# A change to a kernel

A Trainium2 kernel in Tile. Each change is traced through the code before it is run; then its result is given, and at the end why.

## The inputs

From the reference program:

~~~python
D_MODEL = 1024
BATCH = 1
SEQ = 256
DEPTH = 2
CHUNK = 64
N_MEM = 256
D_MIX = D_MODEL
D_GLA = D_MIX // 2
D_SGU = D_MIX - D_GLA
GLA_HEADS = 4
D_QK = D_GLA // 2
GLA_DK = D_QK // GLA_HEADS
GLA_DV = D_GLA // GLA_HEADS
GATE_RANK = 16
GATE_TEMP = 16.0
SGU_GROUPS = 4
SGU_BLOCK = 128
SGU_CH = D_SGU // SGU_GROUPS
XATTN_HEADS = 4
XATTN_DH = D_MODEL // XATTN_HEADS
N_EXPERTS = 16
N_EXPERT_GROUPS = 4
EXPERTS_PER_GROUP = N_EXPERTS // N_EXPERT_GROUPS
TOP_K = 2
D_EXPERT = D_MODEL // 2
DN_ALPHA = (2.0 * DEPTH) ** 0.25
DN_BETA = (8.0 * DEPTH) ** -0.25
LN_EPS = 1e-5
RMS_EPS = 1e-6
D_IN = 2 * D_QK + 2 * D_GLA + GATE_RANK + 2 * D_SGU
N_EVEN = (DEPTH + 1) // 2
N_ODD = DEPTH // 2
HEAD_DIM = 64
NEG = -1e30
BIG = 1e30
NORM_EPS = 1e-6
N_BUCKETS = 32
MAX_DISTANCE = 1024
N_BIAS_HEADS = 8
NSA_HEADS = 8
NSA_KV_HEADS = 2
NSA_GROUP = NSA_HEADS // NSA_KV_HEADS
CMP_LEN = 32
CMP_STRIDE = 16
CMP_HIDDEN = 256
SLC_BLOCK = 64
SLC_TOPN = 16
NSA_WINDOW = 512
NSA_QBLOCK = 128
def setup_inputs(seed=0):
    out = dict(first_inputs(seed))
    for name, value in second_inputs(seed + 1).items():
        if name != "x":
            out[name + "_2"] = value
    return out
def setup_inputs(seed=0):
    import zlib
    import numpy as np
    out = dict(_drawn_inputs(seed))
    spreads = {}
    factors = {'final_norm_2': 2.877,
     'norm_mix_2': 3.256,
     'nsa_pos_k_2': 8.0,
     'mla_q_norm_2': 6.135,
     'mla_kv_norm_2': 6.065,
     'swa_sinks_2': 8.0}
    for name, (base, spread) in spreads.items():
        noise = np.random.default_rng([zlib.crc32(name.encode()), seed]).standard_normal(out[name].shape)
        drawn = base * np.exp(spread * noise) if base else spread * noise
        out[name] = jnp.asarray(drawn.astype(out[name].dtype))
    for name, factor in factors.items():
        out[name] = (out[name] * factor).astype(out[name].dtype)
    return out
~~~

## The kernel

This version passes the check below. Parts that the changes do not touch are left out, as marked.

~~~python
import math
from contextlib import ExitStack
import numpy as np
import concourse.bass as bass
import concourse.tile as tile
from concourse import mybir
from concourse._compat import with_exitstack
FT = mybir.dt.float32
FR = mybir.dt.float32r
BF = mybir.dt.bfloat16
I32 = mybir.dt.int32
AF = mybir.ActivationFunctionType
OP = mybir.AluOpType
AX = mybir.AxisListType
PSUM = bass.MemoryType.PSUM
T = 256
D = 1024
NK = D // 128
E = 16
# ... lines 20 to 51 left out
def kernel_body(ctx: ExitStack, tc: tile.TileContext, a: dict, out: bass.AP, stop=None, skip=0):
    nc = tc.nc
    V, S, G, PE, SP = nc.vector, nc.scalar, nc.gpsimd, nc.tensor, nc.sync
# ... lines 55 to 61 left out
    def b4(name, shape, dt=FT):
        return act.tile(list(shape), dt, name=name, tag="b4", bufs=4)
    def t2(name, shape, dt=FT):
        return act.tile(list(shape), dt, name=name, tag="t2", bufs=6)
    def t1(name, shape, dt=FT):
        return act.tile(list(shape), dt, name=name, tag="t1", bufs=6)
    def tiny(name, shape, dt=FT):
        return act.tile(list(shape), dt, name=name, tag="tiny", bufs=12)
    def acc(name, shape=(128, 512)):
        return psum.tile(list(shape), FT, name=name, tag="acc", bufs=4)
    def wk(name, shape=(128, 512)):
        return psum.tile(list(shape), FT, name=name, tag="wk", bufs=3)
    def ov(name, shape=(128, 512)):
        return psum.tile(list(shape), FT, name=name, tag="ov", bufs=1)
# ... lines 76 to 105 left out
                w = act.tile([128, 2, 512], FR, name="wp", tag="wp", bufs=5)
# ... lines 107 to 111 left out
        eng.tensor_tensor(lo, src, hi.bitcast(FT), op=OP.subtract)
# ... lines 113 to 122 left out
    def affine(dst, src, scale, bias, eng=None):
# ... lines 124 to 148 left out
    ident = ctile([128, 128], name="ident")
    V.tensor_scalar(ident, jp, 0.0, None, op0=OP.is_equal)
    identr = ctile([128, 128], FR, name="identr")
    V.tensor_copy(identr, ident)
    after = ctile([128, 128], name="after")
    V.tensor_scalar(after, jp, 0.0, None, op0=OP.is_lt)
    V.memset(after[64:128, 0:64], 0.0)
    before = ctile([128, 128], BF, name="before")
    V.tensor_scalar(before, jp, 0.0, None, op0=OP.is_gt)
    flip = ctile([128, 128], name="flip")
    G.iota(flip, pattern=[[1, 128]], base=-127, channel_multiplier=1, allow_small_or_imprecise_dtypes=True)
    V.tensor_scalar(flip, flip, 0.0, None, op0=OP.is_equal)
# ... lines 161 to 172 left out
    slots = ctile([128, 2, 64], name="slots")
    G.iota(slots, pattern=[[0, 2], [1, 64]], base=1, channel_multiplier=0,
           allow_small_or_imprecise_dtypes=True)
    tokid = ctile([128, 1], name="tokid")
    G.iota(tokid, pattern=[[0, 1]], base=0, channel_multiplier=1, allow_small_or_imprecise_dtypes=True)
    zerob = ctile([128, 128], BF, name="zerob")
# ... lines 179 to 190 left out
        for tt in range(2):
# ... lines 192 to 195 left out
        V.tensor_scalar(csn, csn, 1.0, None, op0=OP.add)
        V.reciprocal(csn, csn)
        V.tensor_tensor(cs, csn, col("c", 0, 8), op=OP.mult)
    def tables():
# ... lines 200 to 203 left out
        S.dma_start(rb, bass.AP(tensor=a["rbias"].tensor, offset=a["rbias"].offset, ap=[[0, 128], [E, 2], [1, E]]))
        oh = act.tile([33, 512], FT, name="onehot", tag="t2", bufs=6)
# ... lines 206 to 210 left out
        for n, w in zip(("w_router", "router_w"), raw):
            wr.append(ctile([128, NK, 2 * E], FR, name=n))
            split(wr[-1][:, :, 0:E], wr[-1][:, :, E:2 * E], w)
        vp = wk("vp", (128, 512))
        PE.matmul(vp[0:8, :], tb, oh, start=True, stop=True)
        vr = act.tile([8, 512], FT, name="vr", tag="t2", bufs=6)
        cp(vr, vp[0:8, :])
        S.dma_start(vd, vr)
    def rsqrt(v, n, pre, eps, name="rs"):
        m = tiny(name + "m", [128, n])
        V.tensor_scalar(m, v, pre, eps, op0=OP.mult, op1=OP.add)
        y = tiny(name, [128, n])
        V.tensor_scalar(y.bitcast(I32), m.bitcast(I32), 1, None, op0=OP.arith_shift_right)
        V.tensor_scalar(y.bitcast(I32), y.bitcast(I32), -1.0, 1597463007.0, op0=OP.mult, op1=OP.add)
        V.tensor_scalar(m, m, -0.5, None, op0=OP.mult)
        h = tiny(name + "h", [128, n])
        for _ in range(3):
# ... lines 228 to 235 left out
    def to_T(dst, zs, g, b):
        for q in range(4):
            p = acc("tp", (128, 2, T))
            t = t2("xf", [128, 2, T])
            for j in range(2):
                f = 2 * q + j
                for tt in range(2):
                    PE.transpose(p[:, j, tt * 128:(tt + 1) * 128], zs[tt][:, f * 128:(f + 1) * 128], ident)
# ... lines 244 to 247 left out
    def row_bcast(vec, name):
        t = act.tile([128, D], FT, name=name, tag="b4", bufs=4)
        for q in range(2):
            p = wk("bc", (128, 4, 128))
            for j in range(4):
                PE.transpose(p[:, j, :], vec[:, 4 * q + j:4 * q + j + 1].to_broadcast([128, 128]), ident)
# ... lines 254 to 256 left out
        for tt in range(2):
            SP.dma_start(out[0, tt * 128:(tt + 1) * 128, :], tiles[tt])
    def normalise(x, z, scale, bias, eng):
        for q in range(2):
            s = slice(q * 512, (q + 1) * 512)
            if eng == "S":
                S.activation(z[:, s], x[:, s], AF.Identity, bias=0.0 if bias is None else bias, scale=scale)
            elif bias is None:
                V.tensor_scalar(z[:, s], x[:, s], scale, None, op0=OP.mult)
            else:
                V.tensor_scalar(z[:, s], x[:, s], scale, bias, op0=OP.mult, op1=OP.add)
    def ln_norm(hps, alpha, resid):
        zs = []
        mv = tiny("mv", [128, 2, 2])
        for tt in range(2):
            z = act.tile([128, D], FT, name="z", tag="z", bufs=4)
            st = tiny("st", [128, 2, 6])
            for q in range(2):
                s = slice(q * 512, (q + 1) * 512)
# ... lines 276 to 280 left out
        nb = tiny("nb", [128, 2])
        V.scalar_tensor_tensor(nb, mv[:, :, 0], -1.0, rs, op0=OP.mult, op1=OP.mult)
        for tt in range(2):
# ... lines 284 to 294 left out
    def token_major(zs, l, i, eng=G):
        nonlocal xk
        rows = []
        for j in range(2):
            t = act.tile([128, D], FT, name="lnrow", tag="b4", bufs=4)
            src = a["ln_rows"]
            S.dma_start(t, bass.AP(tensor=src.tensor, offset=src.offset + ((3 * l + i) * 2 + j) * D, ap=[[0, 128], [1, D]]))
            rows.append(t)
        xk = []
        for tt in range(2):
            t = act.tile([128, D], FT, name="xtok", tag="xtok", bufs=2)
# ... lines 306 to 308 left out
    def three(out, lhs, rhs, first, last, **kw):
        for i, (x, y) in enumerate(((0, 0), (0, 1), (1, 0))):
            PE.matmul(out, lhs[x], rhs[y], start=first and i == 0, stop=last and i == 2, **kw)
    def out_proj(o, name, *idx):
        h = [[acc("h") for _ in range(2)] for _ in range(2)]
        for q in range(2):
            for k, wh, wl in cut(name, *idx, cuts=CUT512, i=q):
                for tt in range(2):
                    ts = slice(tt * 128, (tt + 1) * 128)
                    three(h[tt][q], (o[0][:, k, ts], o[1][:, k, ts]), (wh, wl), k == 0, k == NK - 1)
        return h
    def lane(name, shape=(128, 512)):
        turn[2] += 1
        return (wk if turn[2] % 4 else ov)(name, shape)
    def proj_T(w, blocks, src, emit, bank=lane):
        ps = [bank("pj", (128, 2, T)) for _ in range(0, len(blocks), 2)]
        for k, wh, wl in w:
            for j, c in enumerate(blocks):
                cs_ = slice(c, c + 128)
                three(ps[j // 2][:, j % 2, :], (wh[:, cs_], wl[:, cs_]), (src[0][:, k, :], src[1][:, k, :]),
                      k == 0 and j % 2 == 0, k == NK - 1, skip_group_check=True)
        for i, p in enumerate(ps):
            n = min(2, len(blocks) - 2 * i)
            emit(2 * i, n, p[:, :n, :])
    def to(dst, scale=None):
        def emit(j, n, p):
            if scale is None:
                cp(dst[:, j:j + n, :], p)
            else:
                S.activation(dst[:, j:j + n, :], p, AF.Copy, scale=scale)
        return emit
    def proj(w, c0, c1, src, name="pr", bank=lane):
        ps = [bank(name) for _ in range(2)]
        for k, wh, wl in w:
            for tt in range(2):
                ts = slice(tt * 128, (tt + 1) * 128)
                three(ps[tt][:, :c1 - c0], (src[0][:, k, ts], src[1][:, k, ts]), (wh[:, c0:c1], wl[:, c0:c1]),
                      k == 0, k == NK - 1)
        return ps
    def select_top2(p, weigh, name):
        n = 2 * E
        cmp = t1("cmp", [128, 2 * E * 4])
        eq = t1("eq", [128, 2 * E * 4])
        pe = p.rearrange("p t (g e) -> p (t g) e", e=4)
        a0 = pe[:, :, :, None].to_broadcast([128, 8, 4, 4])
        a1 = pe[:, :, None, :].to_broadcast([128, 8, 4, 4])
        c4 = cmp.rearrange("p (g e f) -> p g e f", e=4, f=4)
        e4 = eq.rearrange("p (g e f) -> p g e f", e=4, f=4)
        lo = lower4[:, None, :, :].to_broadcast([128, 8, 4, 4])
        V.tensor_tensor(c4, a1, a0, op=OP.is_gt)
        V.tensor_tensor(e4, a1, a0, op=OP.is_equal)
        V.tensor_tensor(e4, e4, lo, op=OP.mult)
        V.tensor_tensor(c4, c4, e4, op=OP.add)
        rank = tiny("rank", [128, n])
        V.tensor_reduce(rank, cmp.rearrange("p (g f) -> p g f", f=4), axis=AX.X, op=OP.add)
        sel = tiny("sel", [128, n])
        V.tensor_scalar(sel, rank, 2.0, None, op0=OP.is_lt)
        pf = p.rearrange("p t e -> p (t e)")
        sp = tiny("spv", [128, n])
        V.tensor_tensor(sp, sel, pf, op=OP.mult)
        gs = tiny("gs", [128, 8])
        V.tensor_reduce(gs, sp.rearrange("p (g f) -> p g f", f=4), axis=AX.X, op=OP.add)
        g3 = gs.rearrange("p (t g) -> p t g", g=4)
        b0 = g3[:, :, :, None].to_broadcast([128, 2, 4, 4])
        b1 = g3[:, :, None, :].to_broadcast([128, 2, 4, 4])
        gc = tiny("gc", [128, 32])
        ge = tiny("ge", [128, 32])
        gc4 = gc.rearrange("p (t g f) -> p t g f", g=4, f=4)
        ge4 = ge.rearrange("p (t g f) -> p t g f", g=4, f=4)
        lo2 = lower4[:, None, :, :].to_broadcast([128, 2, 4, 4])
        V.tensor_tensor(gc4, b1, b0, op=OP.is_gt)
        V.tensor_tensor(ge4, b1, b0, op=OP.is_equal)
        V.tensor_tensor(ge4, ge4, lo2, op=OP.mult)
        V.tensor_tensor(gc4, gc4, ge4, op=OP.add)
        gr = tiny("gr", [128, 8])
        V.tensor_reduce(gr, gc.rearrange("p (g f) -> p g f", f=4), axis=AX.X, op=OP.add)
        V.tensor_scalar(gr, gr, 1.0, None, op0=OP.is_lt)
        m = tiny("m", [128, 2, E])
        V.tensor_tensor(m.rearrange("p t (g e) -> p (t g) e", e=4), sel.rearrange("p (g e) -> p g e", e=4),
                        gr[:, :, None].to_broadcast([128, 8, 4]), op=OP.mult)
        gate = act.tile([128, 2, E], FT, name="gate", tag="gate", bufs=1)
        V.tensor_tensor(gate, m, weigh, op=OP.mult)
        sm = tiny("gsum", [128, 2])
        V.tensor_reduce(sm, gate, axis=AX.X, op=OP.add)
        V.reciprocal(sm, sm)
        V.tensor_tensor(gate, gate, sm[:, :, None].to_broadcast([128, 2, E]), op=OP.mult)
        return m, gate
    def moe(second, zs, hT, g, b, names, l, between=lambda: None):
        zh, zl = pair("yz", (128, 2, D))
        for tt in range(2):
            V.tensor_copy(zh[:, tt, :], zs[tt])
            G.tensor_tensor(zl[:, tt, :], zs[tt], zh[:, tt, :].bitcast(FT), op=OP.subtract)
        lt = wk("lt", (2 * E, T))
        for k in range(NK):
            for i in range(2):
                PE.matmul(lt, wr[int(second)][:, k, :], hT[i][:, k, :], start=k == 0 and i == 0,
                          stop=k == NK - 1 and i == 1)
        lts = t1("lts", [2 * E, T])
        V.tensor_copy(lts, lt)
        lg = wk("lg", (128, 2, E))
        for tt in range(2):
            PE.matmul(lg[:, tt, :], lts[:, tt * 128:(tt + 1) * 128], twice, start=True, stop=True)
        between()
        p = tiny("prob", [128, 2, E])
        if second:
            aff = tiny("aff", [128, 2, E])
            S.activation(aff, lg, AF.Exp, scale=-1.0)
            V.tensor_scalar(aff, aff, 1.0, None, op0=OP.add)
            V.reciprocal(aff, aff)
            V.tensor_tensor(p, aff, rb[:, 1:2, :].to_broadcast([128, 2, E]), op=OP.add)
            m, gate = select_top2(p, aff, "b")
        else:
            V.tensor_tensor(p, lg, rb[:, 0:1, :].to_broadcast([128, 2, E]), op=OP.add)
            mx = tiny("mx", [128, 2])
            V.tensor_reduce(mx, p, axis=AX.X, op=OP.max)
            V.tensor_tensor(p, p, mx[:, :, None].to_broadcast([128, 2, E]), op=OP.subtract)
# ... lines 425 to 427 left out
            V.tensor_tensor(p, p, mx[:, :, None].to_broadcast([128, 2, E]), op=OP.mult)
            m, gate = select_top2(p, p, "a")
        mb = act.tile([128, 2, E], BF, name="mb", tag="mb", bufs=1)
        V.tensor_copy(mb, m)
        pp = wk("pos", (128, 3, E))
# ... lines 433 to 437 left out
        posm = act.tile([128, 2, E], FT, name="posm", tag="posm", bufs=1)
        V.scalar_tensor_tensor(posm, pp[:, 0:2, :], 1.0, m, op0=OP.add, op1=OP.mult)
        cnt = act.tile([1, E], I32, name="cnt", tag="cnt", bufs=2)
        V.tensor_copy(cnt, pp[0:1, 2, :])
        y = [[acc("y") for _ in range(2)] for _ in range(2)]
        for tt in range(2):
            for c in range(2):
                PE.matmul(y[tt][c], zerob, zerob[:, None, :].to_broadcast([128, 4, 128]), start=True, stop=False, skip_group_check=True)
        def choose(e0, n, pos):
            sel = t2("sel", [128, 2, n * 64], FR)
            for tt in range(2):
                V.tensor_tensor(sel[:, tt, :].rearrange("p (e s) -> p e s", e=n),
                                slots[:, 0:1, :].to_broadcast([128, n, 64]),
                                pos[:, tt, e0:e0 + n, None].to_broadcast([128, n, 64]), op=OP.is_equal)
            return sel
        def gather(sel, xg, w, f0, bank):
            per = 512 // w
            ps = bank("xg", (128, per, w))
            for j in range(per):
                fs = slice((f0 + j) * 128, (f0 + j + 1) * 128)
                for i, z in enumerate((zh, zh, zl, zl)):
                    PE.matmul(ps[:, j, :], z[:, i % 2, fs], sel[:, i % 2, :], start=i == 0, stop=i == 3)
            turn[0] += 1
# ... lines 461 to 546 stand in the diff
            return act.tile([128, NK, 256], FT, name="xg", tag="xh" if i % 2 else "xl", bufs=1)
        xg = slots_of(0)
        for f0 in (0, 2):
            gather(sel, xg, 256, f0, wk)
# ... lines 551 to 557 stand in the diff
            ws = (expert(names[0], l, e), expert(names[1], l, e), expert(names[2], l, e, n=D))
            if i == 2 and e + 2 < E:
                nsel = choose(e + 2, 4, posm)
                nxg = slots_of(e // 4 + 1)
# ... lines 562 to 582 stand in the diff
        wa2 = act.tile([17, 256], FT, name="wa2", tag="wa2", bufs=1)
        S.dma_start(wa2, a["w_a2"][:, l])
        wsT = act.tile([128, 4, 128], FT, name="wsT", tag="wsT", bufs=1)
        S.dma_start(wsT, a["w_s"][:, l])
        V.memset(wsT[64:128, :, 0:64], 0.0)
        tm = t2("tm", [128, 4, 128])
        S.dma_start(tm.rearrange("p a b -> p (a b)"),
                    bass.AP(tensor=a["b_s"].tensor, offset=a["b_s"].offset + 512 * l, ap=[[0, 128], [1, 512]]))
        rw = acc("rw", (128, 4, 128))
        PE.matmul(rw.rearrange("p a b -> p (a b)"), onesf, wsT.rearrange("p g t -> p (g t)"),
                  start=True, stop=True)
        for gi in range(4):
            V.scalar_tensor_tensor(tm[:, gi, :], rw[:, gi, :], col(f"sgu_b{l}", gi), tm[:, gi, :],
                                   op0=OP.mult, op1=OP.add)
        yT = pair("y")
        def wi(i):
            return cut("w_in", l, cuts=IN_CUTS, i=i)
        kt = t2("kt", [128, 2, 256])
        at_ = t1("at", [128, 2, 16])
        for tt, p in enumerate(proj(wi(0), 0, 272, xT, "kp")):
            V.tensor_copy(at_[:, tt, :], p[:, 256:272])
            V.tensor_copy(kt[:, tt, :], p[:, :256])
        pa = acc("pal", (16, T))
        for tt in range(2):
            PE.transpose(pa[:, tt * 128:(tt + 1) * 128], at_[:, tt, :], ident)
        al = t1("al", [17, T])
# ... lines 609 to 611 left out
        for tt in range(2):
            PE.matmul(zp[:, tt, :], al[:, tt * 128:(tt + 1) * 128], wa2, start=True, stop=True)
        lg = t2("lgz", [128, 2, 256])
        S.activation(lg, zp, AF.Abs)
        S.activation(lg, lg, AF.Exp, scale=-1.0)
        S.activation(lg, lg, AF.Ln, bias=1.0)
        V.scalar_tensor_tensor(lg, zp, 0.0, lg, op0=OP.min, op1=OP.subtract)
        qT = t2("qT", [128, 2, T])
        proj_T(wi(1), (0, 128), xT, to(qT, 0.125))
        dp, db = acc("dp", (128, 2, 256)), acc("db", (128, 2, 4))
        for tt in range(2):
# ... lines 623 to 626 left out
        ex = t2("ex", [128, 2, 256])
        S.activation(ex, dp, AF.Exp, scale=1.0 / 16)
        eb = tiny("eb", [128, 2, 2, 2])
        S.activation(eb.rearrange("p t j c -> p t (j c)"), db, AF.Exp, scale=1.0 / 16)
        V.tensor_tensor(ex, kt, ex, op=OP.mult)
        kd = ex
        vt = b4("vt", [128, 2, 512])
        for tt, p in enumerate(proj(wi(2), 0, 512, xT, "vp")):
# ... lines 635 to 637 left out
        for c in range(4):
# ... lines 639 to 644 left out
            sn = t1("state", [128, 2, 128])
# ... lines 646 to 652 left out
            if c == 0:
                op = [acc("o", (128, 2, 2, 128)) for _ in range(2)]
# ... lines 655 to 662 left out
        vs = [t2("vs", [128, 4, 128]) for _ in range(2)]
        st6 = t1("st6", [128, 8, 6])
        mv = tiny("mv4", [128, 8, 2])
        for tt in range(2):
# ... lines 667 to 672 left out
        for tt in range(2):
            for gi in range(4):
                i = 4 * tt + gi
                V.tensor_scalar(vs[tt][:, gi, :], vs[tt][:, gi, :], mv[:, i, 0:1], rs[:, i:i + 1],
                                op0=OP.subtract, op1=OP.mult)
        rp = proj(wi(4), 0, 512, xT, "rp")
        for tt in range(2):
            mp = wk("mp", (128, 4, 128))
            for gi in range(4):
                PE.matmul(mp[:, gi, :], vs[tt][:, gi, :], wsT[:, gi, :], start=True, stop=True)
# ... lines 683 to 685 left out
        ss = tiny("ss", [128, 8])
        for tt in range(2):
            sq = t1("sq", [128, 128])
# ... lines 689 to 691 left out
        V.tensor_scalar(rs, rs, 0.5, None, op0=OP.mult)
        for tt in range(2):
            sr = t2("sr", [128, 512])
            S.activation(sr, rp[tt], AF.Tanh, scale=0.5)
            V.scalar_tensor_tensor(sr, sr, 1.0, rp[tt], op0=OP.add, op1=OP.mult)
            yg = t2("yg", [128, 4, 128])
# ... lines 698 to 700 left out
            tp = acc("ytp", (128, 4, 128))
            for h in range(4):
                PE.transpose(tp[:, h, :], yg[:, h, :], ident)
            for h in range(4):
                V.tensor_scalar(yg[:, h, :], tp[:, h, :], col(f"gla_g{l}", h), None, op0=OP.mult)
            ts = slice(tt * 128, (tt + 1) * 128)
# ... lines 707 to 710 left out
        for tt in range(2):
            ts = slice(tt * 128, (tt + 1) * 128)
# ... lines 713 to 721 left out
    def memory():
        memT = b8("memh", dt=FR), b8("meml", dt=FR)
        load_pair(*memT, a["memT"])
        return memT
    def mem_kv(l, kT=None):
# ... lines 727 to 730 left out
        vm = b8("vm", (128, 2, D))
# ... lines 732 to 740 left out
        fill()
        for q in range(2):
            for tt, p in enumerate(proj(cut("wv_x", l, cuts=CUT512, i=q), 0, 512, memT, "vmp")):
                cp(vm[:, tt, q * 512:(q + 1) * 512], p)
        return kT, vm
    def xattn(l, kT, vm):
        qT = []
        oT = pair("yx")
        def scores(h):
            ps = wk("s", (128, 2, T))
            for tt in range(2):
                for j in range(2):
                    PE.matmul(ps[:, tt, :], qT[2 * h + j][:, tt * 128:(tt + 1) * 128], kT[:, 2 * h + j, :],
                              start=j == 0, stop=j == 1)
            mx = tiny("mxx", [128, 2])
            V.tensor_reduce(mx, ps, axis=AX.X, op=OP.max)
            V.tensor_scalar(mx, mx, -1.0 / 16, None, op0=OP.mult)
            p = t2("p", [128, 2, T])
            sm = tiny("smx", [128, 2])
            for tt in range(2):
                S.activation(p[:, tt, :], ps[:, tt, :], AF.Exp, bias=mx[:, tt:tt + 1], scale=1.0 / 16,
# ... lines 762 to 766 left out
        def values(h, p):
            tp = wk("pt", (128, 2, T))
            for mt in range(2):
                for tt in range(2):
                    PE.transpose(tp[:, mt, tt * 128:(tt + 1) * 128], p[:, tt, mt * 128:(mt + 1) * 128], ident)
            pT = t2("pT", [128, 2, T])
            cp(pT, tp)
            po = wk("po", (128, 2, T))
# ... lines 775 to 779 left out
        ps = []
        for q in range(2):
# ... lines 782 to 784 left out
            ps += [scores(2 * q), scores(2 * q + 1)]
        for h in range(4):
            values(h, ps[h])
# ... lines 788 to 791 left out
    def ada_cut(l, n, pe):
        p = None
        if pe:
            p = ov("ap", (128, 128))
        else:
            s = act.tile([128, 512], FT, name="as", tag="as", bufs=1)
        for k0, t in units("ada_w", l, chunk=n * CW):
            for i in range(t.shape[1]):
                k = k0 + i
                ck = cs[:, k:k + 1]
                if pe:
                    for c in range(4):
                        PE.matmul(p[c * 32:(c + 1) * 32, :], ck.to_broadcast([128, 32]), t[:, i, c * 128:(c + 1) * 128],
                                  start=k == 0, stop=k == NK - 1)
# ... lines 806 to 809 left out
        if not pe:
            yield
            p = ov("ap", (128, 128))
# ... lines 813 to 817 left out
        p = ov("at", (128, 128))
        PE.transpose(p, r, ident)
# ... lines 820 to 826 left out
    def fill(n=1, pe=False):
        for _ in range(n):
            advance()
            while pe and cuts_open:
                advance()
            g = ada_cut(*cuts_left.pop(0), pe)
            next(g)
            cuts_open.append(g)
# ... lines 835 to 848 left out
        for tt in range(2):
# ... lines 850 to 859 left out
        for tt in range(2):
# ... lines 861 to 866 left out
        for tt in range(2):
# ... lines 868 to 892 left out
        S.dma_start(tabs, bass.AP(tensor=a["tabs"].tensor, offset=a["tabs"].offset, ap=[[0, 128], [33, 8], [1, 33]]))
# ... lines 894 to 897 left out
        for tt in range(2):
# ... lines 899 to 912 left out
    class Attend:
# ... lines 914 to 916 left out
        def scores(self):
# ... lines 918 to 921 left out
            for i, h in enumerate(heads):
                ps = wk("as")
# ... lines 924 to 947 left out
        def values(self):
            ss, sm = self.ss, self.sm
            for i, h in enumerate(self.heads):
                for tt, cs_ in PART:
                    V.tensor_scalar(ss[:, i, cs_], ss[:, i, cs_], sm[:, i, tt:tt + 1], None, op0=OP.mult)
                tp = wk("atp", (128, 3, 128))
# ... lines 954 to 956 left out
                pT = t2("apT", [128, 384])
                cp(pT, tp.rearrange("p a b -> p (a b)"))
                o = self.po(h)
                PE.matmul(o, self.vfun(h, 0), pT[:, 0:256], start=self.start, stop=False, skip_group_check=True)
                PE.matmul(o[:, 128:256], self.vfun(h, 1), pT[:, 256:384], start=False, stop=self.stop,
                          skip_group_check=True)
# ... lines 963 to 971 left out
    def half(t, h, *rest):
        s = (h % 2) * 64
        return t[(slice(s, s + 64),) + rest]
    def dup_copy(dst, ps):
        for kv in range(2):
            for c in range(2):
                cp(dst[c * 64:c * 64 + 64, kv, :], ps[kv * 64:kv * 64 + 64, :])
    def even_mixer(hT, vd):
        bc = act.tile([128, 2, 8, 15], FT, name="bc", tag="t1", bufs=6)
        bias = hankel(vd, bc)
        posk = act.tile([128, 2, 2, 16], FT, name="pos", tag="pos", bufs=1)
        S.dma_start(posk, a["nsa_pos"])
        cw2 = act.tile([128, 2, 2, 64], FT, name="cw2", tag="wsT", bufs=1)
# ... lines 985 to 988 left out
        win = [t2("win", [128, 16, 32]) for _ in range(2)]
        for w in win:
            V.memset(w[:, :, 30:32], 0.0)
        ksd, kwd = t2("ksd", [128, 2, T]), t2("kwd", [128, 2, T])
        def emit(j, n, p):
            for m in range(2):
# ... lines 995 to 997 left out
                for kv in range(2):
                    for par in range(2):
                        base = p[kv * 64:kv * 64 + 64, m, par:par + 1]
                        src = bass.AP(tensor=base.tensor, offset=base.offset,
                                      ap=[list(base.ap[0]), [2, 16], [16, 15]])
                        V.tensor_tensor(win[m][par * 64:par * 64 + 64, :, kv * 15:kv * 15 + 15], src,
                                        posk[par * 64:par * 64 + 64, m, par, :, None].to_broadcast([64, 16, 15]),
# ... lines 1005 to 1008 left out
        fill()
        cmpd = act.tile([128, 2, 15], FT, name="kcmp", tag="kcmp", bufs=1)
        vcmp = act.tile([15, 2, 64], FT, name="vcmp", tag="t1", bufs=6)
        for i, name in enumerate(("ck_w1", "cv_w1")):
# ... lines 1013 to 1017 left out
            part = t1("part", [128, 256])
# ... lines 1019 to 1038 left out
        fill()
        vsv, vwv = t1("vsv", [128, 2, 128]), t1("vwv", [128, 2, 128])
        gt = act.tile([128, 2, 8, 3], FT, name="gt", tag="gt", bufs=1)
        for tt, p in enumerate(proj(wi(2), 0, 280, hT, "vwp")):
            S.activation(gt[:, tt].rearrange("p h c -> p (h c)"), p[:, 256:280], AF.Exp, scale=-1.0)
            S.activation(vsv[:, tt, :], p[:, 0:128], AF.Copy)
            S.activation(vwv[:, tt, :], p[:, 128:256], AF.Copy)
        V.tensor_scalar(gt, gt, 1.0, None, op0=OP.add)
# ... lines 1047 to 1051 left out
        V.tensor_scalar(late, tokid, 30.5, None, op0=OP.is_gt)
        V.tensor_scalar(gc[:, :, 0], gc[:, :, 0], late, None, op0=OP.mult)
        oT = pair("ye")
        po = [acc("poA", (128, 2, T)) for _ in range(2)]
        def po_of(h):
            return po[h // 4][(h % 2) * 64:(h % 2) * 64 + 64, (h % 4) // 2, :]
        cps = [wk("cs", (128, 8, 16)) for _ in range(2)]
        for h in range(8):
            for tt in range(2):
                PE.matmul(cps[h % 2][:, (h // 2) * 2 + tt, 0:15], half(qa, h, h // 2, slice(tt * 128, tt * 128 + 128)),
                          half(cmpd, h, h // 4, slice(None)), start=True, stop=True)
        sc = t1("cmps", [128, 8, 2, 15])
# ... lines 1064 to 1066 left out
        cm = tiny("cmm", [128, 8, 2])
        V.tensor_reduce(cm, sc, axis=AX.X, op=OP.max)
        V.tensor_tensor(sc, sc, cm[:, :, :, None].to_broadcast([128, 8, 2, 15]), op=OP.subtract)
        S.activation(sc, sc, AF.Exp)
        V.tensor_reduce(cm, sc, axis=AX.X, op=OP.add)
        V.reciprocal(cm, cm)
        V.tensor_tensor(cm, cm, gc, op=OP.mult)
        V.tensor_tensor(sc, sc, cm[:, :, :, None].to_broadcast([128, 8, 2, 15]), op=OP.mult)
        for h0 in range(0, 8, 2):
            tp = wk("ctp", (15, 2, T))
            for i in range(2):
                for tt in range(2):
                    PE.transpose(tp[:, i, tt * 128:(tt + 1) * 128], sc[:, h0 + i, tt, :], ident)
            pT = t2("cpT", [15, 2, T])
            cp(pT, tp)
            for i in range(2):
                PE.matmul(po_of(h0 + i), vcmp[:, (h0 + i) // 4, :], pT[:, i, :], start=(h0 + i) % 4 < 2, stop=False,
                          skip_group_check=True)
        def branch(br, kd, vv):
            return [Attend([h0, h0 + 1], lambda h: [(half(qa, h, h // 2), half(kd, h, h // 4))],
                           lambda h, s: vv[:, s, (h // 4) * 64:(h // 4) * 64 + 64],
                           lambda h: bias[:, h, :],
                           lambda hs: gt[:, :, hs[0]:hs[-1] + 1, br].rearrange("p t h -> p h t"),
# ... lines 1090 to 1097 left out
        for tt, p in enumerate(proj(wi(5), 0, 512, hT, "vbp", acc)):
            cp(vb[:, tt, :], p)
        fill()
        po2 = [acc("poB", (128, 2, T)) for _ in range(2)]
# ... lines 1102 to 1108 left out
    def odd_mixer(hT, vd):
        bias = hankel(vd)
        near = act.tile([128, 128], FT, name="near", tag="t1", bufs=6)
        V.tensor_scalar(near, jp, 0.0, NEG, op0=OP.is_le, op1=OP.mult)
        V.tensor_tensor(bias[:, :, 0:128], bias[:, :, 0:128], near[:, None, :].to_broadcast([128, 8, 128]),
                        op=OP.add)
        rope = act.tile([128, 2, T], FT, name="rope", tag="t2", bufs=6)
# ... lines 1116 to 1120 left out
        cqT = t2("cqT", [128, 2, T])
        ckT = t1("ckT", [128, T])
        for tt, p in enumerate(proj(wi(0), 0, 384, hT, "cp")):
            r1 = rms_rows(p[:, 0:256], 256)
            r2 = rms_rows(p[:, 256:384], 128)
            cn = t2("cn", [128, 384])
            V.tensor_scalar(cn[:, 0:256], p[:, 0:256], r1, None, op0=OP.mult)
            V.tensor_scalar(cn[:, 256:384], p[:, 256:384], r2, None, op0=OP.mult)
            tp = wk("cnt", (128, 3, 128))
            for j in range(3):
                PE.transpose(tp[:, j, :], cn[:, j * 128:(j + 1) * 128], ident)
            ts = slice(tt * 128, tt * 128 + 128)
            for j in range(2):
                V.tensor_scalar(cqT[:, j, ts], tp[:, j, :], col("qn", j), None, op0=OP.mult)
            V.tensor_scalar(ckT[:, ts], tp[:, 2, :], col("kvn"), None, op0=OP.mult)
        fill()
        qd = b4("qd", [128, 4, T])
        proj_T(wi(1), (0, 128, 256, 384), hT, to(qd, 0.125))
        def rotate(dst, pa, pb):
            ta = t2("ra", [128, 2, T])
# ... lines 1141 to 1143 left out
        kr = t1("kr", [128, T])
        kdd = t2("kdd", [128, 2, T])
        def emit(j, n, p):
            ta = t2("ra", [64, 2, T])
# ... lines 1148 to 1153 left out
        vdv = t1("vdv", [128, 2, 128])
        for tt, p in enumerate(proj(wi(3), 0, 128, hT, "vdp")):
            cp(vdv[:, tt, :], p[:, :128])
        fill()
# ... lines 1158 to 1161 left out
        qr = t2("qr", [128, 2, T])
        for j0 in range(0, 4, 2):
            p = wk("qnp", (128, 2, T))
# ... lines 1165 to 1168 left out
            S.activation(qn[:, j0:j0 + 2, :], p, AF.Copy, scale=sc)
            p = wk("knp", (128, 2, T))
# ... lines 1171 to 1173 left out
        for j in range(2):
            pab = [wk("qrp", (128, 256)) for _ in range(2)]
# ... lines 1176 to 1180 left out
        V.tensor_scalar(qr, qr, sc, None, op0=OP.mult)
        vm = b4("vml", [128, 2, 512])
        for tt in range(2):
            p = wk("vmp")
            PE.matmul(p, ckT[:, tt * 128:(tt + 1) * 128], w[2][:, 512:1024], start=True, stop=True)
            cp(vm[:, tt, :], p)
        causal = act.tile([128, T], FT, name="causal", tag="t1", bufs=6)
        V.memset(causal[:, 0:128], 0.0)
        V.tensor_scalar(causal[:, 128:256], jp, 0.0, NEG, op0=OP.is_gt, op1=OP.mult)
        oT = pair("yo")
        fill()
        po = [acc("poC", (128, 2, T)) for _ in range(2)]
        attend([Attend([h0, h0 + 1], lambda h: [(qn[:, h, :], kn[:, h, :]), (half(qr, h, h // 2), half(kr, h))],
                       lambda h, s: vm[:, s, h * 128:(h + 1) * 128], lambda h: causal, None,
                       lambda h: po[h // 2][:, h % 2, :], True, True) for h0 in range(0, 4, 2)])
        for i in range(2):
            split(oT[0][:, 2 * i:2 * i + 2, :], oT[1][:, 2 * i:2 * i + 2, :], po[i], V)
        po2 = [acc("poD", (128, 2, T)) for _ in range(2)]
        attend([Attend([h0, h0 + 1], lambda h: [(half(qd, h, h // 2), half(kdd, h, h // 4))],
                       lambda h, s: vdv[:, s, (h // 4) * 64:(h // 4) * 64 + 64], lambda h: bias[:, h, :], None,
                       lambda h: po2[h // 4][(h % 2) * 64:(h % 2) * 64 + 64, (h % 4) // 2, :], True, True, pad=pad)
                for h0 in range(0, 8, 2)])
        for i in range(2):
            split(oT[0][:, 4 + 2 * i:6 + 2 * i, :], oT[1][:, 4 + 2 * i:6 + 2 * i, :], po2[i], V)
        return out_proj(oT, "od_w_out")
    def at(s, tiles=None):
        if stop == s:
            dump(tiles or xk)
        return stop == s
    if skip:
        setup()
        list(tables())
    kT = None
    for l in range(DEPTH):
        if skip > l:
            fill(5 + 4 * l)
            continue
        h = first_mixer(l)
        kT, vm = mem_kv(l, kT)
        residual_ln(h, l, 0)
        if at(f"mix{l}"):
            return
        h = xattn(l, kT, vm)
        fill(2, True)
        zs = residual_ln(h, l, 1, late=True)
        if stop == f"xattn{l}":
            token_major(zs, l, 1)
        if at(f"xattn{l}"):
            return
        g, b = lncol(l, 1)
        def between():
            fill(2, True)
            token_major(zs, l, 1)
        y = moe(False, zs, xT, g, b, ("w_gate", "w_up", "w_down"), l, between)
        if l + 1 < DEPTH:
            memT, kT = memory(), keys()
            mem_k(l + 1, kT, 0, memT)
        residual_ln(y, l, 2, last=l == DEPTH - 1)
        if at(f"moe{l}"):
            return
    for l in range(DEPTH):
        if skip > 2 + l:
            fill(9)
            continue
        fill(2, True)
# ... lines 1246 to 1249 left out
        if l == 0:
            fill(2, True)
# ... lines 1252 to 1256 left out
        def between():
            nonlocal gB
            if l == 0:
                fill(2, True)
# ... lines 1261 to 1267 left out
    for tt in range(2):
        z = act.tile([128, D], FT, name="z", tag="z", bufs=4)
        for q in range(2):
            s = slice(q * 512, (q + 1) * 512)
# ... lines 1272 to 1297 left out
def _pads():
    o = np.zeros((128, 2, 2, 2, 33), np.float32)
    for i, w in enumerate((512, 128)):
# ... lines 1301 to 1306 left out
def layout(v):
# ... lines 1308 to 1310 left out
    o["x"] = x.reshape(2, 128, D)
    o["xT"] = _lay(x.T, [(0, T)]).reshape(128, NK, T)
    o["memT"] = _lay(v["mem"][0].T, [(0, T)]).reshape(128, NK, T)
# ... lines 1314 to 1322 left out
    o["w_router"] = _lay(v["w_router"], [(0, E)]).reshape(128, NK, E)
    o["router_w"] = _lay(v["router_w_2"], [(0, E)]).reshape(128, NK, E)
    o["rbias"] = np.stack([v["b_router"], v["router_b_2"]])
    for n, m in (("w_gate", "w_gate"), ("w_up", "w_up"), ("w_down", "w_down"),
# ... lines 1327 to 1329 left out
        o[n] = w.reshape(2, E, k, 128, w.shape[3]).transpose(0, 1, 3, 2, 4).reshape(2, E, 128, CW)
    o["ada_w"] = _lays(v["ada_w_2"], ADA_CUTS)
    w = v["ev_w_in_2"][0]
    at = np.cumsum([0, 512, 128, 128, 128, 128, 128, 128, 24, 512, 512, 512])
# ... lines 1334 to 1339 left out
    pos = [v[n][0].reshape(16, 2, 64).transpose(2, 1, 0) for n in ("nsa_pos_k_2", "nsa_pos_v_2")]
    pos = np.stack(pos, 1)
    o["nsa_pos"] = np.concatenate([pos, pos], 0)
# ... lines 1343 to 1373 left out
def build(arrays, stop=None, skip=0):
# ... lines 1375 to 1381 left out
    out = nc.dram_tensor("out_0_dram", [1, T, D], FT, kind="ExternalOutput").ap()
# ... lines 1383 to 1391 left out
~~~

## The check

Each version is built for the chip and then run in the instruction-level simulator with its race detector on. The run must end, and the outputs must be finite and agree with the reference within bounds. A version can fail by a data race, a semaphore race, a deadlock, NaN or inf, wrong values, a read of memory that it has not written, or a refusal by the build. The simulator fills memory that was never written with NaN and refuses most reads of bytes that still belong to an earlier tile. Tile gives a tile its slot at its first write; tiles of one tag take their slots in the order in which the code first writes them, while other ready work may be reordered; a deadlock over slots is found when the kernel is built. The race detector takes semaphore waits and drains, with what follows from them, as order. Queue order serves between TensorE's matmuls and transposes, except in the row-tile case below; on another engine it does not order a compute instruction's write after an earlier compute instruction's read, whatever the distance. It also counts as data races, when nothing orders them, two engines on one PSUM bank and 32-partition quadrant, reads included; two matmuls from different row tiles of one tiling mode into one bank and quadrant; and two Pool instructions in which different Q7 cores both read or both write the same 16 partitions, the cores being counted from each operand's start partition. A wait on an engine's compute instruction covers its earlier compute instructions. Most reads of SBUF or PSUM bytes last written under another tensor's name are refused, padding included.

## Change 1, to the kernel above

~~~diff
--- before.py
+++ after.py
@@ -461,86 +461,84 @@
             for j in range(per):
                 f = f0 + j
                 affine(xg[:, f, :], ps[:, j, :], g[:, f:f + 1], b[:, f:f + 1], "SV"[turn[0] % 2])
-        def front(hs, xs, ws, bank, half_way=lambda: None):
-            gu = bank("gu", (128, 2, 256))
+        def front(hs, xs, ws, bank, w=64, half_way=lambda: None):
+            n = 4 * w
+            gu = bank("gu", (128, 2, n))
             for i in range(2):
                 for k in range(NK):
-                    for c in range(2):
-                        PE.matmul(gu[c * 64:(c + 1) * 64, i, :], xs[:, k, :],
-                                  ws[i][k][:, c * 256:(c + 1) * 256], start=k == 0, stop=k == NK - 1)
+                    for c in range(128 // w):
+                        PE.matmul(gu[c * w:(c + 1) * w, i, :], xs[:, k, :], ws[i][k][:, c * n:(c + 1) * n],
+                                  start=k == 0, stop=k == NK - 1)
                     if i == 0 and k == 3:
                         half_way()
             S.activation(hs, gu[:, 0, :], AF.Silu)
             V.tensor_tensor(hs, hs, gu[:, 1, :], op=OP.mult)
-        def turned(hp, hs, bank):
-            tp = bank("ht", (128, 2, 128))
-            for j in range(2):
+        def turned(hp, hs, bank, w=64):
+            n = w // 32
+            tp = bank("ht", (128, n, 128))
+            for j in range(n):
                 PE.transpose(tp[:, j, :], hs[:, j * 128:(j + 1) * 128], ident)
             S.activation(hp, tp, AF.Copy)
-        def down(hp, wd, bank):
-            dn = bank("dn")
+        def down(hp, wd, bank, w=64):
+            m, n = w // 32, 8 * w
+            dn = bank("dn", (128, n))
             for k in range(4):
-                lhs = hp[:, k % 2, (k // 2) * 64:(k // 2) * 64 + 64]
-                for c in range(2):
-                    PE.matmul(dn[c * 64:(c + 1) * 64, :], lhs, wd[k][:, c * 512:(c + 1) * 512], start=k == 0,
-                              stop=k == 3)
+                lhs = hp[:, k % m, (k // m) * w:(k // m + 1) * w]
+                for c in range(128 // w):
+                    PE.matmul(dn[c * w:(c + 1) * w, :], lhs, wd[k][:, c * n:(c + 1) * n], start=k == 0, stop=k == 3)
             return dn
-        def slot_map(e):
+        def slot_map(pos, e, w=64, bank=wk):
             one = t1("one", [128, 2, 128])
             for tt in range(2):
-                V.tensor_scalar(one[:, tt, :], slots.rearrange("p a b -> p (a b)"), posm[:, tt, e:e + 1], None,
-                                op0=OP.is_equal)
-            tp = wk("pt", (128, 3, 128))
+                V.tensor_scalar(one[:, tt, :].rearrange("p (c s) -> p c s", s=w),
+                                slots[:, 0:1, 0:w].to_broadcast([128, 128 // w, w]), pos[tt], None, op0=OP.is_equal)
+            tp = bank("pt", (128, 3, 128))
             for tt in range(2):
                 PE.transpose(tp[:, tt, :], one[:, tt, :], ident)
             for tt in range(2):
                 PE.matmul(tp[:, 2, 0:1], one[:, tt, :], gate[:, tt, e:e + 1], start=tt == 0, stop=tt == 1)
             pt = t1("pmap", [128, 2, 128], FR)
             V.tensor_copy(pt, tp[:, 0:2, :])
-            w = tiny("wcol", [128, 1])
-            V.tensor_copy(w, tp[:, 2, 0:1])
-            return pt, w
-        def finish(dn, w):
-            d = [t2("ds", [128, 512], FR) for _ in range(2)]
-            S.activation(d[0], dn, AF.Copy, scale=w)
-            V.scalar_tensor_tensor(d[1], dn, w, d[0].bitcast(FT), op0=OP.mult, op1=OP.subtract)
+            wc = tiny("wcol", [128, 1])
+            V.tensor_copy(wc, tp[:, 2, 0:1])
+            return pt, wc
+        def finish(dn, wc, w=64):
+            d = [t2("ds", [128, 8 * w], FR) for _ in range(2)]
+            S.activation(d[0], dn, AF.Copy, scale=wc)
+            V.scalar_tensor_tensor(d[1], dn, wc, d[0].bitcast(FT), op0=OP.mult, op1=OP.subtract)
             return d
-        def scatter(pt, d):
+        def scatter(pt, d, w=64):
+            n = 8 * w
             for tt in range(2):
                 for i in range(2):
-                    for c in range(2):
-                        s = slice(c * 64, c * 64 + 64)
-                        PE.matmul(y[tt][c], pt[s, tt, :], d[i][s, :], start=False, stop=False,
+                    for c in range(128 // w):
+                        s = slice(c * w, (c + 1) * w)
+                        o = c * n % 512
+                        PE.matmul(y[tt][c * n // 512][:, o:o + n], pt[s, tt, :], d[i][s, :], start=False, stop=False,
                                   skip_group_check=True)
-        ovx, ovy = (act.tile([128, D], FT, name="ovs", tag="z", bufs=4) for _ in range(2))
-        def overflow(e, j, ws):
-            xo = ovx[:, 0:512].rearrange("p (f s) -> p f s", f=NK)
-            pw = ovx[:, 512:768].rearrange("p (a b) -> p a b", a=2)
-            hs, hp = ovx[:, 768:1024], ovy[:, 0:256].rearrange("p (a b) -> p a b", a=2)
-            pt = ovy[:, 256:512].rearrange("p (a b) -> p a b", a=2)
-            ds = ovy[:, 512:1024]
+        LEVELS = ((64, 32), (96, 64), (160, 64), (224, 32))
+        def overflow(e, level, ws, xo, hs, hp):
+            base, w = LEVELS[level]
+            full = xo, hs, hp
+            xo, hs, hp = xo[:, :, 0:w], hs[:, 0:4 * w], hp[:, 0:w // 32, :]
+            pj = act.tile([128, 2], FT, name="posj", tag="posj", bufs=1)
+            V.tensor_scalar(pj, posm[:, :, e], -float(base), None, op0=OP.add)
             sel = act.tile([128, 2, 64], FR, name="selo", tag="selo", bufs=1)
-            pj = act.tile([128, 2], FT, name="posj", tag="posj", bufs=1)
-            V.tensor_scalar(pj, posm[:, :, e], -64.0 * j, None, op0=OP.add)
-            for tt in range(2):
-                V.tensor_scalar(sel[:, tt, :], slots[:, 0, :], pj[:, tt:tt + 1], None, op0=OP.is_equal)
-                V.tensor_scalar(pw[:, tt, :], slots.rearrange("p a b -> p (a b)"), pj[:, tt:tt + 1],
-                                gate[:, tt, e:e + 1], op0=OP.is_equal, op1=OP.mult)
-            gather(sel, xo, 64, 0, ov)
-            front(hs, xo, ws, ov)
-            turned(hp, hs, ov)
-            tp = ov("pto", (128, 2, 128))
-            for tt in range(2):
-                PE.transpose(tp[:, tt, :], pw[:, tt, :], ident)
-            V.tensor_copy(pt, tp)
-            S.activation(ds, down(hp, ws[2], ov), AF.Copy)
-            for tt in range(2):
-                for c in range(2):
-                    PE.matmul(y[tt][c], pt[c * 64:(c + 1) * 64, tt, :], ds[c * 64:(c + 1) * 64, :],
-                              start=False, stop=False, skip_group_check=True)
-            if j < 3:
-                with tc.If(counts[e] > 64 * (j + 1)):
-                    overflow(e, j + 1, ws)
+            V.tensor_tensor(sel[:, :, 0:w], slots[:, :, 0:w], pj[:, :, None].to_broadcast([128, 2, w]), op=OP.is_equal)
+            ps = ov("xo", (128, NK, w))
+            for f in range(NK):
+                for i, z in enumerate((zh, zh, zl, zl)):
+                    PE.matmul(ps[:, f, :], z[:, i % 2, f * 128:(f + 1) * 128], sel[:, i % 2, 0:w], start=i == 0,
+                              stop=i == 3)
+            V.tensor_tensor(xo, ps, g[:, 0:NK, None].to_broadcast([128, NK, w]), op=OP.mult)
+            V.tensor_tensor(xo, xo, b[:, 0:NK, None].to_broadcast([128, NK, w]), op=OP.add)
+            front(hs, xo, ws, ov, w)
+            pt, wc = slot_map([pj[:, tt:tt + 1] for tt in range(2)], e, w, ov)
+            turned(hp, hs, ov, w)
+            scatter(pt, finish(down(hp, ws[2], ov, w), wc, w), w)
+            if level < 3:
+                with tc.If(counts[e] > LEVELS[level + 1][0]):
+                    overflow(e, level + 1, ws, *full)
         counts = {}
         sel = choose(0, 4, posm)
         def slots_of(i):
@@ -551,7 +549,9 @@
         def rest():
             for f0 in (4, 6):
                 gather(sel, xg, 256, f0, wk)
-        maps = slot_map(0)
+        def mapped(e):
+            return slot_map([posm[:, tt, e:e + 1] for tt in range(2)], e)
+        maps = mapped(0)
         late, back_ = [], None
         for e in range(E):
             i = e % 4
@@ -562,21 +562,22 @@
                 for f0 in range(0, NK, 2):
                     late.append(lambda f0=f0, s_=nsel, x_=nxg: gather(s_, x_, 256, f0, wk))
             hs, hp = t1("hs", [128, 256]), t1("hp", [128, 2, 128])
-            front(hs, xg[:, :, i * 64:(i + 1) * 64], ws, wk, (lambda: None) if e else rest)
+            xs = xg[:, :, i * 64:(i + 1) * 64]
+            front(hs, xs, ws, wk, half_way=(lambda: None) if e else rest)
             if back_:
                 scatter(*back_)
             turned(hp, hs, wk)
             for _ in range(2):
                 if late:
                     late.pop(0)()
-            nmaps = slot_map(e + 1) if e + 1 < E else None
+            nmaps = mapped(e + 1) if e + 1 < E else None
             back_ = (maps[0], finish(down(hp, ws[2], wk), maps[1]))
             maps = nmaps
             if i == 3 and e + 1 < E:
                 sel, xg = nsel, nxg
             counts[e] = nc.values_load(cnt[0:1, e:e + 1], min_val=0, max_val=T)
             with tc.If(counts[e] > 64):
-                overflow(e, 1, ws)
+                overflow(e, 0, ws, xs, hs, hp)
         scatter(*back_)
         return y
     def first_mixer(l):
~~~

### Trace

1. The hunks in the diff's order.
- `front` gains `w`. `gu` becomes (128, 2, 4w), with `128 // w` column blocks.
- `turned` has `w // 32` transposes, and `down` has `n = 8 * w` and `128 // w` blocks.
- `slot_map` takes `pos`, `w` and `bank`, and compares against a broadcast of `slots[:, 0:1, 0:w]`.
- `finish` and `scatter` take `w`. The `y` bank index is now `c * n // 512`, with column offset `o`.
- `overflow` drops `ovx`/`ovy` (tag z). It uses the caller's `xs`, `hs` and `hp`, the table `LEVELS`, one `ov` bank for all of `xo`, and t1/t2/tiny tiles for maps and products.
- The main loop adds `mapped`, names `xs`, and calls `overflow(e, 0, ws, xs, hs, hp)`.

2. Coverage of slots. `LEVELS` bases and widths are 64+32, 96+64, 160+64 and 224+32, so slots 65..96, 97..160, 161..224 and 225..256 follow the 64 of the main path. Nesting tests `counts[e] > LEVELS[level + 1][0]`, giving 96, 160 and 224. `pj = posm - base` stays 1-based, and unselected tokens go negative and match nothing. No gap and no double count.

3. `front` at w=32: n=128, c=0..3. The output `gu[c*32:(c+1)*32, i, :]` has 128 columns, and the weights `c*128:(c+1)*128` cover 512. The contraction is 128 rows, so there is one row tile; the column tiles start at 0/32/64/96, which is legal. `gu` takes 2·128·4 = 1024 B. `start` at i=1 clears bits over the bank, but the i=0 groups are complete by then and data is kept. At w=64 the expressions reduce to the old ones. Closed.

4. `turned` and `down` at w=32. `hs` row c·32+s, column j holds feature c·128+j. One transpose gives `hp[j, 0, c*32+s]`. In `down`, m=1, `k % 1 = 0`, and lhs is `hp[:, 0, k*32:(k+1)*32]`, matching block k. `dn` is (128, 256), and block c holds output columns c·256..c·256+255. At w=64, k=3 gives `hp[:, 1, 64:128]`, as before. Closed.

5. `slot_map` at w=32. `one` is viewed as (c=4, s=32), repeating the slot test, so row c·32+s of `pt` is the token map of slot s. `wc` carries the gate on all 128 rows. All 128 columns of `one` are written. The `pos[tt]` slices are [128,1]. Closed.

6. Is `xs` still needed when it is overwritten? Expert e's columns `i*64:(i+1)*64` of `xg` are read only by its own `front`, which precedes the If. `hs` was consumed by `turned`, and `hp` by `down`. The later `scatter(*back_)` reads only `maps[0]` and the `ds` pair. `xo[:, :, 0:w]` is fully written for the width that `front` reads. Level 1 uses `full`, so width 64 returns after width 32. Closed.

7. Could slots run out inside the If? Tag t1 (6): `hs`, `hp`, `pmap` of e (in `back_`) and `pmap` of e+1 make four. `one` and the overflow `pmap` make six, and both are dead before the next level's pair. Tag t2 (6): `back_`'s two `ds`, `nsel` at i=2, and two new `ds` make five. Tag `ov` (1): `xo`, `gu`, `pt`, `ht` and `dn` are each first written after the preceding one's last read in code order. `posj` and `selo` end before the nested If. No cycle in the printed lines; two z tiles disappear.

8. The new vector forms. `V.tensor_tensor(xo, ps, g[...])` has one PSUM input and one broadcast. `ps` is (128, 8, 64) at most, exactly 2048 B. The multiply then add gives the affine g·x+b. `sel[:, :, 0:w]` is written for the columns that the matmuls read. Legal.

9. `scatter` at w=64: n=512. c=0 gives rows 0:64, `y[tt][0]`, o=0; c=1 gives rows 64:128, `y[tt][1]`, o=0. Each row tile has its own bank. The i=1 pass repeats the same pairing.

10. `scatter` at w=32: n=256.
- c=0: rows 0:32 of `pt` and `d[i]`, `0//512 = 0`, `y[tt][0][:, 0:256]`.
- c=1: rows 32:64, `256//512 = 0`, o=256, `y[tt][0][:, 256:512]`.
- c=2: rows 64:96, `512//512 = 1`, o=0, `y[tt][1][:, 0:256]`.
- c=3: rows 96:128, `768//512 = 1`, o=256, `y[tt][1][:, 256:512]`.
The arithmetic is right. The question is whether c=0 and c=1 may write one bank. The contraction is 32 rows at start partitions 0 and 32, so these are row tiles 0 and 1 of one 32-row mode. Each output spans all 128 partitions, hence all four quadrants of the bank of `y[tt][0]`. Disjoint columns do not help, since the bank × quadrant is shared.

11. What orders the two? They are successive `PE.matmul` calls with `start=False`, and no other engine's result lies between them: `pt` and `d[0]` are ready before the loop's first trips. Queue order holds between TensorE's matmuls and transposes except across row tiles of one mode into one bank and quadrant. The Trainium skill's PSUM page states that two TensorE writes from different row tiles of one mode into one bank × quadrant raise a collision, or silently wrong sums for tiny widths. Nothing in `scatter` adds a wait. The same holds for c=2/c=3 on `y[tt][1]`, and for c=1 of i=0 followed, after c=2 and c=3, by c=0 of i=1.

12. Does the w=32 path execute? Level 0 is (64, 32), so any expert with more than 64 of the 256 tokens enters it. The mean load is 256·2/16 = 32, and group selection concentrates tokens. The counts depend on data not given here. There are 16 experts in each of several MoE calls, so one above 64 is likely. If no expert exceeded 64, the fault would lie dormant.

13. Other row-tile uses: in `front` and `down`, c selects column tiles with the full 128-row contraction, so both stay clean. The main-path `scatter` at w=64 is unchanged.

14. Weighing: indices, coverage, lifetimes and slots hold. The fault is the 32-row `scatter`, which puts two row tiles into one `y` bank with only queue order between them. It is met on the first expert over 64 tokens, on every schedule. Forecast: a data race on the PSUM bank of `y[tt][0]`.

Verdict before the run: it fails with a data race (chance of passing: 12 in 100).

### Result

The version deadlocked.

~~~text
DeadlockException: Deadlock detected!
Tile cw2_26179 (needed by I-26180, InstDMACopy from kernel.py::986) is waiting for a slot of tag 'wsT' of pool 'act' (bufs=1); all of that tag's slots are held by wsT_13227.
Tile w_3827 (needed by I-3828, InstDMACopy from kernel.py::97) is waiting for a slot of tag 'u' of pool 'act' (bufs=10); all of that tag's slots are held by w_2517, w_2519, w_2525, w_2527, w_3177, w_3179, w_3181, w_3187, w_3189, w_3825.
Tile w_3833 (needed by I-3834, InstDMACopy from kernel.py::97) is waiting for a slot of tag 'wp' of pool 'act' (bufs=5); all of that tag's slots are held by w_2521, w_2523, w_3183, w_3185, w_3831.
Tile w_5813 (needed by I-5814, InstDMACopy from kernel.py::97) is waiting for a slot of tag 'z' of pool 'act' (bufs=4); all of that tag's slots are held by w_2529, w_2531, w_4495, w_4497.
Tile w_6461 (needed by I-6462, InstDMACopy from kernel.py::97) is waiting for a slot of tag 'b4' of pool 'act' (bufs=4); all of that tag's slots are held by w_3821, w_3823, w_5165, w_5167.
Tile one_2742 (needed by I-2635, BassTileConditionalBlock from kernel.py::579) is waiting for a slot of tag 't1' of pool 'act' (bufs=6); only 4 of that tag's slots are held (by hp_2534, hs_2533, pmap_2513, pmap_2604), but this control-flow block can't start until as many are free as its body uses.
If the tiles on a line above must be live at the same time, raise bufs= for their tag or give some of them another tag.
  line 1390, in kernel: nc = build(arrays)
  line 1384, in build: with tile.TileContext(nc) as tc:
~~~

## Trying a fix

The last waiting line says that the block I-2635, `tc.If(counts[e] > 64)`, waits for tag `t1`, bufs=6, on behalf of `one_2742`. Four slots are held: `hs_2533`, `hp_2534`, `pmap_2513` and `pmap_2604`. The first two are now used inside the block, and the maps are needed by scatters after it, so two stay free. The body wants more: four nested levels trace eight `t1` tiles from `slot_map`, and eight `ds` in `t2`. Step 7 counted one level's live pair; the block reserves for its whole body. The `wp`, `u`, `z`, `b4` and `wsT` lines are likely its consequences. Dropping `ovx`/`ovy` set this off. The repair tried here supplies scratch made before the If: two `z` tiles, as before, and `hs` for `one`. Step 11's row-tile race is real too and is mended here.

~~~diff
--- before.py
+++ after.py
@@ -488,6 +488,7 @@
                     PE.matmul(dn[c * w:(c + 1) * w, :], lhs, wd[k][:, c * n:(c + 1) * n], start=k == 0, stop=k == 3)
             return dn
-        def slot_map(pos, e, w=64, bank=wk):
-            one = t1("one", [128, 2, 128])
+        def slot_map(pos, e, w=64, bank=wk, one=None, pt=None, wc=None):
+            if one is None:
+                one = t1("one", [128, 2, 128])
             for tt in range(2):
                 V.tensor_scalar(one[:, tt, :].rearrange("p (c s) -> p c s", s=w),
@@ -498,32 +499,46 @@
             for tt in range(2):
                 PE.matmul(tp[:, 2, 0:1], one[:, tt, :], gate[:, tt, e:e + 1], start=tt == 0, stop=tt == 1)
-            pt = t1("pmap", [128, 2, 128], FR)
+            if pt is None:
+                pt = t1("pmap", [128, 2, 128], FR)
             V.tensor_copy(pt, tp[:, 0:2, :])
-            wc = tiny("wcol", [128, 1])
-            V.tensor_copy(wc, tp[:, 2, 0:1])
+            if wc is None:
+                wc = tiny("wcol", [128, 1])
+            if w == 64:
+                V.tensor_copy(wc, tp[:, 2, 0:1])
+            else:
+                V.memset(wc, 0.0)
+                for c in range(4):
+                    V.tensor_copy(wc[c * 32:(c + 1) * 32, c % 2:c % 2 + 1], tp[c * 32:(c + 1) * 32, 2, 0:1])
             return pt, wc
-        def finish(dn, wc, w=64):
-            d = [t2("ds", [128, 8 * w], FR) for _ in range(2)]
-            S.activation(d[0], dn, AF.Copy, scale=wc)
-            V.scalar_tensor_tensor(d[1], dn, wc, d[0].bitcast(FT), op0=OP.mult, op1=OP.subtract)
+        def finish(dn, wc, w=64, d=None):
+            if d is None:
+                d = [t2("ds", [128, 512], FR) for _ in range(2)]
+            for j in range(64 // w):
+                s = slice(j * 8 * w, (j + 1) * 8 * w)
+                S.activation(d[0][:, s], dn, AF.Copy, scale=wc[:, j:j + 1])
+                V.scalar_tensor_tensor(d[1][:, s], dn, wc[:, j:j + 1], d[0][:, s].bitcast(FT), op0=OP.mult,
+                                       op1=OP.subtract)
             return d
-        def scatter(pt, d, w=64):
-            n = 8 * w
+        def scatter(pt, d):
             for tt in range(2):
                 for i in range(2):
-                    for c in range(128 // w):
-                        s = slice(c * w, (c + 1) * w)
-                        o = c * n % 512
-                        PE.matmul(y[tt][c * n // 512][:, o:o + n], pt[s, tt, :], d[i][s, :], start=False, stop=False,
+                    for c in range(2):
+                        s = slice(c * 64, c * 64 + 64)
+                        PE.matmul(y[tt][c], pt[s, tt, :], d[i][s, :], start=False, stop=False,
                                   skip_group_check=True)
+        ovd = act.tile([128, 2, 512], FR, name="ovd", tag="z", bufs=4)
+        ovp = act.tile([128, 2, 128], FR, name="ovp", tag="z", bufs=4)
         LEVELS = ((64, 32), (96, 64), (160, 64), (224, 32))
         def overflow(e, level, ws, xo, hs, hp):
             base, w = LEVELS[level]
             full = xo, hs, hp
+            one = hs.rearrange("p (a b) -> p a b", a=2)
             xo, hs, hp = xo[:, :, 0:w], hs[:, 0:4 * w], hp[:, 0:w // 32, :]
-            pj = act.tile([128, 2], FT, name="posj", tag="posj", bufs=1)
-            V.tensor_scalar(pj, posm[:, :, e], -float(base), None, op0=OP.add)
+            pj = act.tile([128, 4], FT, name="posj", tag="posj", bufs=1)
+            V.tensor_scalar(pj[:, 0:2], posm[:, :, e], -float(base), None, op0=OP.add)
+            pt, wc = slot_map([pj[:, tt:tt + 1] for tt in range(2)], e, w, ov, one, ovp, pj[:, 2:2 + 64 // w])
             sel = act.tile([128, 2, 64], FR, name="selo", tag="selo", bufs=1)
-            V.tensor_tensor(sel[:, :, 0:w], slots[:, :, 0:w], pj[:, :, None].to_broadcast([128, 2, w]), op=OP.is_equal)
+            V.tensor_tensor(sel[:, :, 0:w], slots[:, :, 0:w], pj[:, 0:2, None].to_broadcast([128, 2, w]),
+                            op=OP.is_equal)
             ps = ov("xo", (128, NK, w))
             for f in range(NK):
@@ -534,7 +549,6 @@
             V.tensor_tensor(xo, xo, b[:, 0:NK, None].to_broadcast([128, NK, w]), op=OP.add)
             front(hs, xo, ws, ov, w)
-            pt, wc = slot_map([pj[:, tt:tt + 1] for tt in range(2)], e, w, ov)
             turned(hp, hs, ov, w)
-            scatter(pt, finish(down(hp, ws[2], ov, w), wc, w), w)
+            scatter(pt, finish(down(hp, ws[2], ov, w), wc, w, [ovd[:, i, :] for i in range(2)]))
             if level < 3:
                 with tc.If(counts[e] > LEVELS[level + 1][0]):
~~~

The If body no longer makes a `t1`, `t2` or `tiny` tile; `z` again carries two overflow tiles, as in the passing kernel. `one` borrows `hs` before `front` rewrites it. At width 32 the gate columns zero the other 32-row block, so `scatter` keeps 64-row tiles with one `y` bank each. Risks are the small copies at partitions 32 to 96, lifetimes in `z`, and an unprinted user of these tags. They are modest, though an untried overflow path may hide another fault. Chance of passing: 77 in 100.

The patched version passed the check.

The pass confirms that the build no longer stops; the version was not run on a chip. The patch cures the fault. It gives up the two freed `z` slots, `slot_map` running after `front`, and the narrow `scatter` at width 32. All levels and experts share `ovd` and `ovp`. No run tested the masked `scatter` alone, and nothing printed shows that an expert exceeded 64 tokens, so the pass does not show that the overflow path ran. "the block reserves for its whole body" overstates the message: `selo` and `posj` repeat at each level with `bufs=1`.

## Why change 1 failed

The rule comes from the message: a control-flow block cannot start until as many slots of a tag are free as its body uses. How the builder counts them is not printed. It does not ask for one slot per tile under every tag, as `selo` and `posj` show. Before the change the body's scratch was views of `ovx` and `ovy`, which have tag `z`, so the body, in the printed lines, drew nothing from `t1` or `t2`.

On a chip. The build stops while the instructions are being ordered, so no program exists and nothing reaches a chip.

The trace in hindsight. Step 7 went wrong. It counted the four held slots correctly, then wrote that "`one` and the overflow `pmap` make six, and both are dead before the next level's pair". That took the peak of live tiles as what the block needs, as in straight-line code. It also counted the `ds` pair in `t2` for one level only; the message does not name `t2`. The removed lines were a hint: the body's only own SBUF tiles, `selo` and `posj`, had private tags.

Steps 10 and 11 name a second hazard that holds by the check's row-tile rule, but no run reached it. The patched version lacks it: its `scatter` uses 64-row slices with one bank each, and the gate columns put zeros where a 32-row block must add nothing.

Step 14 repeats step 7's error when it says that slots hold, and so it forecasts a data race where the build already stops.

To carry over. When a change moves pool allocations into a `tc.If` body, and above all a recursive one, count the tiles of each tag over all nested levels against the slots left by tiles that live across the block. A total above those slots is a warning and not a proof, since `selo` and `posj` build with one slot each; the build decides. Do not take the peak of live tiles in the body as what the block needs before it can start.
